# A change to a kernel

A Trainium2 kernel in raw Bass. Each change is traced through the code before it is run; then its result is given, and at the end why.

## The inputs

From the reference program:

~~~python
D_MODEL = 1024
BATCH = 1
SEQ = 512
DEPTH = 2
N_MIXERS = 2
HEAD_DIM = 64
A_Q_HEADS = 12
A_KV_HEADS = 4
A_GROUP = A_Q_HEADS // A_KV_HEADS
WINDOW = 128
BLOCK = 128
SPAN = BLOCK + 2 * WINDOW
B_HEADS = 12
GRID_W = 64
NB_ROWS_MAX = 8
NB_COLS = 16
MEM_HEADS = 4
MEM_LEN = 256
N_BUCKETS = 32
MAX_DISTANCE = 128
D_FF = -(-8 * D_MODEL // (3 * 256)) * 256
RMS_EPS = 1e-6
A_IN = (A_Q_HEADS + 2 * A_KV_HEADS + MEM_HEADS) * HEAD_DIM
B_IN = (3 * B_HEADS + MEM_HEADS) * HEAD_DIM
MIX_WIDTH = (A_Q_HEADS + MEM_HEADS) * HEAD_DIM
NEG = -1e30
DEPTH_2 = 1
DIL_GROUPS = ((128, 1), (512, 4), (2048, 16))
DIL_HEADS_PER_GROUP = 4
N_DIL_HEADS = DIL_HEADS_PER_GROUP * len(DIL_GROUPS)
N_SB_HEADS = 8
DIL_WIDTH = N_DIL_HEADS * HEAD_DIM
DIL_OUT_WIDTH = DIL_HEADS_PER_GROUP * HEAD_DIM
SB_WIDTH = N_SB_HEADS * HEAD_DIM
D_FF_2 = 4 * D_MODEL
NEG_INF = -1e30
IN_COLS = 3 * DIL_WIDTH + 3 * SB_WIDTH + 2 * D_MODEL
_drawn_inputs = setup_inputs
def setup_inputs(seed=0):
    out = dict(first_inputs(seed))
    for name, value in second_inputs(seed + 1).items():
        if name != "x":
            out[name + "_2"] = value
    return out
def setup_inputs(seed=0):
    import zlib
    import numpy as np
    out = dict(_drawn_inputs(seed))
    spreads = {}
    factors = {'sink_a': 8.0,
     'norm_mix_g_2': 8.0,
     'b_gate_2': 8.0,
     'norm_mlp_g_2': 5.097,
     'norm_final_g_2': 2.895}
    for name, (base, spread) in spreads.items():
        noise = np.random.default_rng([zlib.crc32(name.encode()), seed]).standard_normal(out[name].shape)
        drawn = base * np.exp(spread * noise) if base else spread * noise
        out[name] = __import__('jax').numpy.asarray(drawn.astype(out[name].dtype))
    for name, factor in factors.items():
        out[name] = (out[name] * factor).astype(out[name].dtype)
    return out
~~~

## The kernel

This version passes the check below. Parts that the changes do not touch are left out, as marked.

~~~python
import math
from contextlib import ExitStack
import numpy as np
import concourse.bass as bass
from concourse import mybir
P = 128
D = 1024
S = 512
DC = D // P
HD = 64
MEM = 256
FF = 2816
FC = FF // P
GRID = 64
# ... lines 15 to 18 left out
N_SB = 8
# ... lines 20 to 23 left out
    def __init__(self, loops, tiles, width=S):
        self.loops, self.tiles, self.width = loops, tiles, width
        self.units = [u for tile in tiles for u in tile]
        assert loops == 1 or (len(self.units) % 4 == 0 and len(tiles) % 4 == 0)
def program(nc, t, out):
    F32, F32R = mybir.dt.float32, mybir.dt.float32r
    ALU, ACT, AX = mybir.AluOpType, mybir.ActivationFunctionType, mybir.AxisListType
# ... lines 31 to 39 left out
    w_out = [square(t["w_out"][0]), square(t["w_out"][1])]
# ... lines 41 to 57 left out
    with ExitStack() as ctx:
        at = [(nc.sbuf_base + 31) // 32 * 32]
        def place(name, shape, dt=F32, offset=None):
            size = 4 * int(np.prod(shape[1:]))
            if offset is None:
                offset = at[0]
                at[0] += (size + 31) // 32 * 32
            return nc.alloc_sbuf_tensor_at(name, shape, dt, offset=offset)
        xT = place("xT", [P, DC, S])
        h_hi = place("h_hi", [P, DC, S], F32R)
        h_lo_at = at[0]
        h_lo = place("h_lo", [P, DC, S], F32R)
# ... lines 70 to 74 left out
        K = 1024
# ... lines 76 to 81 left out
        v_buf = place("v_buf", [P, 4, 768], F32, high)
        prob = place("prob", [P, 3, 1280], F32, high + 12 * K)
# ... lines 84 to 90 left out
        f_in_big = place("f_in_big", [P, DC, S], F32, low)
        y_buf = place("y_buf", [P, DC, S], F32, low)
        bias = place("bias", [P, 2, 1280])
# ... lines 94 to 99 stand in the diff
        col = place("col", [P, 4])
        col_mem = place("col_mem", [P, 2])
        mk = place("mk", [P, 2, 2, MEM])
        mv = place("mv", [P, 2, 2, 256])
        ident = place("ident", [P, P])
# ... lines 105 to 108 left out
        zero_bias = place("zero_bias", [P, MEM])
        grid_mask = place("grid_mask", [P, GRID])
        gains = place("gains", [P, N_GAINS])
# ... lines 112 to 120 stand in the diff
        toeplitz = place("toeplitz", [N_HEADS, S], F32, high + 17 * K)
        assert at[0] <= nc.sbuf_usable_end, at[0]
        ps = [ctx.enter_context(nc.psum_tensor(f"bank{i}", [P, 512], F32)) for i in range(8)]
        def sem(name):
            return ctx.enter_context(nc.semaphore(name))
        w_loaded = [sem(f"w_loaded{i}") for i in range(4)]
        w_hi_done, w_split, unit_done = sem("w_hi_done"), sem("w_split"), sem("unit_done")
        acc_read_act, merged = sem("acc_read_act"), sem("merged")
        consts_in, mem_in, table_in = sem("consts_in"), sem("mem_in"), sem("table_in")
        x_in = [sem("x_in0"), sem("x_in1")]
        consts_set = sem("consts_set")
        sq_done, sq_pooled, sq_summed = sem("sq_done"), sem("sq_pooled"), sem("sq_summed")
        ln_done, rstd_done, col_ready, col_read = sem("ln_done"), sem("rstd_done"), sem("col_ready"), sem("col_read")
        h_hi_done, h_ready = sem("h_hi_done"), sem("h_ready")
        x_ready, t_pool, t_dve = sem("x_ready"), sem("t_pool"), sem("t_dve")
        acc_read_dve = sem("acc_read_dve")
        act_done, prod_done, a_hi_done, a_ready = sem("act_done"), sem("prod_done"), sem("a_hi_done"), sem("a_ready")
        table_mm, table_set, table_out = sem("table_mm"), sem("table_set"), sem("table_out")
# ... lines 139 to 145 stand in the diff
        l_set, l_masked, c_ready, a_exp = sem("l_set"), sem("l_masked"), sem("c_ready"), sem("a_exp")
        y_ready, y_out = sem("y_ready"), sem("y_out")
        ON_PE = [True, True, False, True, False, True, False, True, False, True, False, False]
        summed_before = [sum(DC if pe else 1 for pe in ON_PE[:n]) for n in range(len(ON_PE) + 1)]
        pooled_before = [2 + (DC - 1) * sum(not pe for pe in ON_PE[:n]) for n in range(len(ON_PE) + 1)]
# ... lines 151 to 156 left out
        def job(head, qtile, q_chunk, half, pieces, vs, o, first, last, head_no):
            j = Job()
            j.head, j.qtile, j.q, j.half = head, qtile, q_chunk, half
            j.pieces, j.vs, j.o, j.first, j.last, j.head_no = pieces, vs, o, first, last, head_no
            j.width = sum(p["width"] for p in pieces)
            return j
        def rows(half):
            return slice(64 * half, 64 * half + 64)
        def mem_jobs(layer, head_no):
            jobs = []
            for m in range(4):
                half, c = m % 2, m // 2
# ... lines 169 to 175 stand in the diff
            return jobs
        def window_jobs():
            jobs = []
            for h in range(N_HEADS):
                half, c, kv, slot = h % 2, h // 2, h // 3, h % 2
                for i in range(4):
                    lo_t, hi_t = max(0, i - 1), min(3, i + 1)
                    keys = P * (hi_t - lo_t + 1)
                    if hi_t == i + 1:
                        b0, first_key, sink = 1 + P * (lo_t - i + 1), 0, keys
                    else:
                        b0, first_key, sink = 0, 1, 0
# ... lines 188 to 195 stand in the diff
            return jobs + mem_jobs(0, N_HEADS)
        def grid_jobs():
            jobs = []
            for h in range(N_HEADS):
                half, c, slot = h % 2, h // 2, h % 2
                for i in range(4):
# ... lines 202 to 208 stand in the diff
            return jobs + mem_jobs(1, N_HEADS)
        def dilated_jobs():
            jobs = []
            for s in range(4):
                half, slot = s % 2, s % 2
                for i in range(4):
                    pieces, vs, col = [], [], 0
                    for g in range(3):
                        c = (4 * g + s) // 2
                        lo_t = max(0, i - 1) if g == 0 else 0
                        keys = P * (i + 1 - lo_t)
                        b0 = P * (lo_t + 3 - i) + (-256 if g == 0 else 256 + 512 * (g - 1))
                        pieces.append(dict(k=k2_buf[rows(half), c, P * lo_t:P * lo_t + keys],
# ... lines 222 to 234 stand in the diff
        @block.sync
        def _(sp):
            for half in range(2):
                part = slice(4 * half, 4 * half + 4)
                sp.dma_start(xT[:, part, :], t["xT"][:, part, :]).then_inc(x_in[half], 16)
            unit = [0]
            def load(base, per_pass, q, j, src, size):
# ... lines 242 to 244 left out
                sp.dma_start(w_raw[:, u % 4, :size], src).then_inc(w_loaded[u % 4], 16)
            def dense(st):
                n = len(st.units)
                def body(q):
                    for j, (src, _, chunks) in enumerate(st.units):
                        load(unit[0], n, q, j, src(q).rearrange("p c j -> p (c j)"), chunks * P)
                if st.loops == 1:
                    body(0)
                else:
                    with sp.Fori(0, st.loops) as q:
                        body(q)
                unit[0] += n * st.loops
            def values(w, groups):
                for g in range(groups):
                    for half in range(2):
                        load(unit[0], 0, 0, 0, w[g][half].rearrange("p c j -> p (c j)"), DC * P)
                        unit[0] += 1
# ... lines 262 to 363 left out
        def _(act):
# ... lines 365 to 385 left out
            def dense(st, read=lambda q, k, done: None, more=True):
                n, base = len(st.units), unit[0]
                def body(q, skip=0):
                    j = 0
                    for k, tile in enumerate(st.tiles):
                        for _ in tile:
                            last = j == n - 1
                            if (more or not last) and j >= skip:
                                size = DC * P if last else st.units[j + 1][2] * P
                                w_hi_of(base, n, q, j + 1, size)
                            j += 1
                        read(q, k, base + n * q + j)
                first = 0
                if st.loops == 1 or ahead[0] > base + 1:
                    body(0, ahead[0] - base - 1)
                    first = 1
                if first < st.loops:
                    with act.Fori(first, st.loops) as q:
                        body(q)
                unit[0] += n * st.loops
                ahead[0] = unit[0] + 1
                side[0] += 1
            def values(groups, read):
                for g in range(groups):
                    for _ in range(2):
                        w_hi_of(unit[0], 0, 0, 1, DC * P)
                        unit[0] += 1
                    ahead[0] = unit[0] + 1
                    read(g, unit[0])
                    side[0] += 1
            def bank(k):
                return ps[4 * (side[0] % 2) + k % 4]
# ... lines 418 to 425 left out
            def squares(n, c, slot, src, width=S):
                square(n, c, src)
                nc.scalar.activation(sq[:, slot, :width], src, ACT.Square).then_inc(sq_done, 1)
            def lead(n, c, slot, src, dst, gain, width=S):
                nc.scalar.activation(dst, src, ACT.Copy, scale=gains[:, bass.ds(gain, 1)]).then_inc(h_hi_done, 1)
                squares(n, c, slot, src, width)
            def statistic(n, dst, width=S, b=0):
# ... lines 433 to 437 left out
                total = ps[4 * ((side[0] + 1) % 2) + b]
                nc.scalar.activation(dst[:, :width], total[:, :width], ACT.Ln, bias=eps[:, 0:1],
                                     scale=1.0 / D).then_inc(ln_done, 1)
                act.wait_ge(ln_done, n + 1)
                nc.scalar.activation(dst[:, :width], dst[:, :width], ACT.Exp, scale=-0.5).then_inc(rstd_done, 1)
            def read_f(n, f, gain):
                def read(q, k, done):
                    act.wait_ge(unit_done, done)
                    c = 4 * q + k
                    squares(n, c, k % 2, bank(k)[:, :])
                    nc.scalar.activation(chunk(f, c), bank(k)[:, :], ACT.Copy,
                                         scale=gains[:, bass.ds(c + gain, 1)]).then_inc(acc_read_act, 1)
                return read
            def columns(k_at, dst, n):
                def read(q, k, done):
                    if k == k_at:
                        cols[0] += 1
                        act.wait_ge(col_ready, cols[0])
                        nc.scalar.activation(dst[:, :n], ps[4 * ((side[0] + 1) % 2) + 2][:, :n], ACT.Copy).then_inc(col_read, 1)
                        if n == 4 and cols[0] == 1:
                            cols[0] += 1
                            act.wait_ge(col_ready, cols[0])
                            nc.scalar.activation(col_mem[:, :], ps[4 * ((side[0] + 1) % 2) + 3][:, :2],
                                                 ACT.Copy).then_inc(col_read, 1)
                return read
# ... lines 463 to 478 stand in the diff
                        if d >= 2:
                            act.wait_ge(pv_done, pv[0] + d - 1)
                        buf = pt_buf(d)
                        tile = 0
                        for p in j.pieces:
                            w = p["keys"]
                            act.wait_ge(t_ready, pieces[0] + 1)
                            nc.scalar.activation(buf[:, tile:tile + w], ps[4 + pieces[0] % 2][:, :w],
# ... lines 487 to 500 stand in the diff
            act.wait_ge(consts_in, 96)
            act.wait_ge(consts_set, 3)
            for c in range(DC):
                if c % 4 == 0:
                    act.wait_ge(x_in[c // 4], 16)
                lead(0, c, c % 2, xT[:, c, :], h_hi[:, c, :], G_MIX_PRE + c)
# ... lines 507 to 512 left out
            def mem_values(layer):
                def read(g, done):
                    act.wait_ge(unit_done, done)
                    for kt in range(2):
                        nc.scalar.activation(mv[:, layer, kt, :], bank(kt)[:, :256], ACT.Copy,
                                             scale=col_mem[:, kt:kt + 1]).then_inc(acc_read_act, 1)
                return read
            def read_values(g, done):
                act.wait_ge(unit_done, done)
# ... lines 522 to 535 stand in the diff
                if k % 2 == 0:
                    act.wait_ge(acc_read_dve, n_dve[0] + 4 * q + k + 1)
                    nc.scalar.activation(act_out[:, p, :], act_out[:, p, :], ACT.Silu).then_inc(act_done, 1)
                else:
                    act.wait_ge(prod_done, n_prod[0] + pair + 1)
                    nc.scalar.copy(chunk(a_hi, pair), raw[:, p, :]).then_inc(a_hi_done, 1)
            for layer in range(2):
                if layer:
                    for c in range(DC):
                        act.wait_ge(x_ready, n_x[0] - DC + c + 1)
                        lead(5, c, c % 2, xT[:, c, :], h_hi[:, c, :], G_MIX_PRE + 8 + c)
                    split_ahead()
                    statistic(5, rstd)
                dense((proj_a, proj_b)[layer], columns(4, col, 4))
                n_dve[0] += (6 + 8 + 2, 14)[layer]
                if layer == 0:
                    dense(mem_k[0])
                    values(1, mem_values(0))
                    n_dve[0] += 2
                    n_act[0] += 2
                    act.wait_ge(unit_done, unit[0])
# ... lines 557 to 564 stand in the diff
                    n_dve[0] += 2
                    n_act[0] += 2
                softmax_jobs(attention[layer], h_hi)
                for inner in range(2):
                    n = 2 + 4 * layer + 2 * inner
                    act.wait_ge(sq_summed, summed_before[n])
                    dense((w_out, down)[inner][layer], read_f(n, (f_in_big, f_in_h)[inner],
                                                              (G_MIX_POST, G_FFN_POST)[inner] + 8 * layer))
                    n_act[0] += DC
# ... lines 574 to 590 left out
            pt_buf = lambda d: (pt0_2, pt1)[d % 2]
# ... lines 592 to 663 left out
        def _(dve):
# ... lines 665 to 674 left out
            def dense(st, read=lambda q, k, done: None, more=True):
                n, base = len(st.units), unit[0]
                def body(q, skip=0):
                    j = 0
                    for k, tile in enumerate(st.tiles):
                        for _ in tile:
                            last = j == n - 1
                            if (more or not last) and j >= skip:
                                w_lo_of(base, n, q, j + 1, DC * P if last else st.units[j + 1][2] * P)
                            j += 1
                        read(q, k, base + n * q + j)
                first = 0
                if st.loops == 1 or ahead[0] > base + 1:
                    body(0, ahead[0] - base - 1)
                    first = 1
                if first < st.loops:
                    with dve.Fori(first, st.loops) as q:
                        body(q)
                unit[0] += n * st.loops
                ahead[0] = unit[0] + 1
                side[0] += 1
            def values(groups):
                for _ in range(2 * groups):
                    w_lo_of(unit[0], 0, 0, 1, DC * P)
                    unit[0] += 1
                ahead[0] = unit[0] + 1
                side[0] += groups
            def bank(k):
                return ps[4 * (side[0] % 2) + k % 4]
            def chunk(tensor, c):
                return tensor[:, bass.ds(c, 1), :].rearrange("p o s -> p (o s)")
            def trail(c, src, dst_hi, dst_lo, gain):
                dve.wait_ge(h_hi_done, n_h[0] + c + 1)
                nc.vector.scalar_tensor_tensor(dst_lo, src, gains[:, bass.ds(gain, 1)], dst_hi.bitcast(F32),
                                               ALU.mult, ALU.subtract).then_inc(h_ready, 1)
            def add_normed(n, f, gain):
                dve.wait_ge(rstd_done, n + 1)
                for c in range(DC + 1):
                    if c < DC:
# ... lines 714 to 716 left out
                        else:
                            nc.vector.tensor_tensor(f[:, c, :], f[:, c, :], rstd[:, :], ALU.mult).then_inc(t_dve, 1)
                            n_td[0] += 1
                            dve.wait_ge(t_dve, n_td[0])
                        nc.vector.tensor_tensor(xT[:, c, :], xT[:, c, :], f[:, c, :], ALU.add).then_inc(x_ready, 1)
                    if c:
                        trail(c - 1, xT[:, c - 1, :], h_hi[:, c - 1, :], h_lo[:, c - 1, :], gain + c - 1)
# ... lines 724 to 729 left out
            def read_qk(q_tiles, dst):
                def read(q, k, done):
                    dve.wait_ge(unit_done, done)
                    scale = HD ** -0.5 if k in q_tiles else 1.0
                    nc.vector.scalar_tensor_tensor(dst(k), bank(k)[:, :], scale, rstd[:, :], ALU.mult,
                                                   ALU.mult).then_inc(acc_read_dve, 1)
# ... lines 736 to 742 stand in the diff
                            dve.wait_ge(bias_in[j.slot], 16 * bias_loads(j))
                            if phase[0] < 2:
                                dve.wait_ge(bias_set, bias_sets(j))
                        if s >= 3:
                            dve.wait_ge(t_ready, turned(jobs, s - 3))
                        for k, p in enumerate(j.pieces):
                            dve.wait_ge(s_ready, masked[0] + 1)
                            if k:
                                dve.wait_ge(s_masked, masked[0])
                            start = low_stat[:, s % 4, k - 1:k] if k else BIG
                            nc.vector.tensor_tensor_reduce(
                                out=prob[:, s % 3, p["at"]:p["at"] + p["width"]],
                                in0=ps[masked[0] % 4][:, :p["width"]], in1=p["bias"], scale=-1.0,
# ... lines 756 to 789 stand in the diff
                return (6 * 0 + j.head // 2 + 1, 6 + 2 * (j.head // 2 + 1), 18 + j.head // 2 + 1)[phase[0]]
            def bias_sets(j):
                return (2 * (j.head + 1), 24 + j.head + 1)[phase[0]]
            dve.wait_ge(table_mm, 1)
            nc.vector.tensor_tensor(toeplitz[:, :], ps[0][:N_HEADS, :], window[:, :], ALU.add).then_inc(table_set, 1)
# ... lines 795 to 797 left out
            for c in range(DC):
                trail(c, xT[:, c, :], h_hi[:, c, :], h_lo[:, c, :], G_MIX_PRE + c)
# ... lines 800 to 805 left out
            def read_proj_a(q, k, done):
                if 6 <= k < 8:
                    dve.wait_ge(unit_done, done)
                    for kv in range(2):
                        for half in range(2):
                            nc.vector.tensor_tensor(k_buf[rows(half), 2 * (k - 6) + kv, :], bank(k)[rows(kv), :],
                                                    rstd[rows(kv), :], ALU.mult).then_inc(acc_read_dve, 1)
                else:
                    read_qk(range(10), lambda k: q_buf[:, k if k < 6 else k - 2, :])(q, k, done)
            def read_mem_k(layer):
                def read(q, k, done):
                    dve.wait_ge(unit_done, done)
                    nc.vector.tensor_tensor(mk[:, layer, k, :], bank(k)[:, :MEM], rstd_mem[:, :],
                                            ALU.mult).then_inc(acc_read_dve, 1)
# ... lines 820 to 947 left out
        def _(pe):
# ... lines 949 to 952 left out
            def bank(k):
                return ps[4 * (side[0] % 2) + k % 4]
# ... lines 955 to 970 left out
            def dense(st, rhs, reads, wait_rhs=None, first_sems=(), on_chunk=None, hooks=None):
                n, base = len(st.units), unit[0]
                begin_side()
                for s, v in first_sems:
                    pe.wait_ge(s, v)
                def body(q):
                    j = 0
                    for k, tile in enumerate(st.tiles):
                        if k >= 4:
                            s, b, per, i = reads[k - 4]
                            pe.wait_ge(s, b + per * q + i + 1)
                        elif not isinstance(q, int):
                            s, b, per, i = reads[(len(st.tiles) - 4 + k) % len(reads)]
                            pe.wait_ge(s, b + per * q - per + i + 1)
                        acc = bank(k)[:, :st.width]
                        steps = [(x, c) for x, (_, _, m) in enumerate(tile) for c in range(m)]
                        for at_, (x, c) in enumerate(steps):
                            if c == 0:
                                u = base + j
                                pe.wait_ge(w_split, base + n * q + j + 1)
                            chunk = tile[x][1] + c
                            if wait_rhs is not None and k == 0 and isinstance(q, int):
                                wait_rhs(chunk)
                            hi, lo = rhs(chunk)
                            cols = slice(P * c, P * c + P)
                            w1, w2 = w_hi[:, u % 2, cols], w_lo[:, u % 2, cols]
                            end = at_ == len(steps) - 1
                            mm(acc, w1, hi, start=at_ == 0, stop=False)
                            mm(acc, w1, lo, start=False, stop=False)
                            last = mm(acc, w2, hi, start=False, stop=end)
                            if c == tile[x][2] - 1:
                                last.then_inc(unit_done, 1)
                                j += 1
                            if on_chunk and k == 0 and isinstance(q, int):
                                on_chunk(chunk)
                        if hooks and isinstance(q, int) and k in hooks:
                            hooks[k]()
                first = 0
                if st.loops == 1 or on_chunk or hooks:
                    body(0)
                    first = 1
                if first < st.loops:
                    with pe.Fori(first, st.loops) as q:
                        body(q)
                unit[0] += n * st.loops
            def act_reads(k, per=None):
                return [(acc_read_act, n_act[0], per or k, i) for i in range(k)]
            def values(groups, hi, lo, tiles, reads_per_group):
                for g in range(groups):
                    begin_side()
                    for half in range(2):
                        u = unit[0]
                        pe.wait_ge(w_split, u + 1)
                        for c in range(4):
                            cols = slice(256 * c, 256 * c + 256)
                            w1, w2 = w_hi[:, u % 2, cols], w_lo[:, u % 2, cols]
                            for kt in range(tiles):
                                keys = slice(P * kt, P * kt + P)
                                a1, a2 = hi[:, 4 * half + c, keys], lo[:, 4 * half + c, keys]
                                acc = bank(kt)[:, :256]
                                mm(acc, a1, w1, start=half == 0 and c == 0, stop=False)
                                mm(acc, a1, w2, start=False, stop=False)
                                last = mm(acc, a2, w1, start=False, stop=half == 1 and c == 3)
                        last.then_inc(unit_done, 1)
                        unit[0] += 1
                    end_side(act=reads_per_group)
# ... lines 1037 to 1044 left out
            def add_pooled(n):
# ... lines 1046 to 1050 left out
                mm(stat_bank()[:, :], ones[:, :], sq[:, 1, :], start=False, stop=True).then_inc(sq_summed, 1)
                n_norm[0] += 1
            def turn_rms(n, src, tiles, b):
                def turn():
                    pe.wait_ge(rstd_done, n + 1)
                    for kt in range(tiles):
                        last = mm(stat_bank(b)[:, kt:kt + 1], src[:, P * kt:P * kt + P], ident[:, 0:1],
                                  start=True, stop=True)
                    last.then_inc(col_ready, 1)
                    n_col[0] += 1
                return turn
            def wait_h(c):
                pe.wait_ge(h_ready, n_h[0] - DC + c + 1)
# ... lines 1064 to 1070 stand in the diff
                            if scored[0] >= 4:
                                pe.wait_ge(s_masked, scored[0] - 3)
                            acc = ps[scored[0] % 4]
                            f, w = p["first_key"], p["keys"]
                            q = p.get("q", j.q)
                            last = mm(acc[:, f:f + w], q, p["k"], start=True, stop=True)
                            if p["sink"] is not None:
                                last = mm(acc[:, p["sink"]:p["sink"] + 1], q, zero_bias[rows(j.half), 0:1],
                                          start=True, stop=True)
                            last.then_inc(s_ready, 1)
                            scored[0] += 1
# ... lines 1082 to 1089 stand in the diff
                            at_ = p["at"] + p["first_key"]
                            for kt in range(p["keys"] // P):
                                last = nc.tensor.transpose(ps[4 + turned[0] % 2][:, P * kt:P * kt + P],
                                                           prob[:, d % 3, at_ + P * kt:at_ + P * kt + P], ident[:, :])
                            last.then_inc(t_ready, 1)
                            turned[0] += 1
                    d = s - S_LAG_V
                    if 0 <= d < n:
# ... lines 1098 to 1112 stand in the diff
            pe.wait_ge(consts_set, 3)
            pe.wait_ge(sq_pooled, 2)
            pe.wait_ge(table_set, 1)
            def h(c):
                return h_hi[:, c, :], h_lo[:, c, :]
# ... lines 1118 to 1129 left out
            for layer in range(2):
# ... lines 1131 to 1133 left out
                reads = [(acc_read_dve, n_dve[0], 0, sum(counts[:i + 1]) - 1) for i in range(len(counts))]
                dense((proj_a, proj_b)[layer], h, reads, wait_h, on_chunk=lambda c: add_square(n, c),
                      hooks={0: mem_stat, 3: turn_both} if layer == 0 else {3: turn_rms(n, rstd, 4, 2)})
                end_side(dve=sum(counts))
                if layer == 0:
                    n_h[0] += DC
# ... lines 1140 to 1146 stand in the diff
                    end_side(dve=2)
# ... lines 1148 to 1154 stand in the diff
                n_h[0] += DC
                dense(gate_up[layer], h, dve_reads(4), wait_h, on_chunk=lambda c: add_square(n + 1, c))
                n_a[0] += FC
                end_side(dve=2 * FC)
                dense(down[layer], a, act_reads(4), first_sems=[(a_ready, n_a[0])])
# ... lines 1160 to 1163 left out
            dense(proj_dil, h, dve_reads(12), wait_h, on_chunk=lambda c: add_square(9, c),
                  hooks={3: turn_rms(9, rstd, 4, 2)})
# ... lines 1166 to 1172 stand in the diff
            wait_reads((n_act[0], n_dve[0], n_x[0]))
            for s in range(N_SB + 2):
                if s < N_SB:
                    z = [ps[3 * (s % 2) + b] for b in range(3)]
                    c, r = s // 2, rows(s % 2)
                    if s >= 2:
                        pe.wait_ge(a_exp, 3 * (s - 1))
                    for b, kts in enumerate(((0,), (1, 3), (2,))):
                        for kt in kts:
                            _, col, _ = STICK[kt]
                            last = mm(z[b][:, col:col + S - P * kt], k2_buf[r, c, P * kt:P * kt + P],
                                      q_buf[r, c, P * kt:], start=kt != 3, stop=False, skip_group_check=True)
                        last.then_inc(z_ready, 1)
                e = s - 1
                if 0 <= e < N_SB:
# ... lines 1188 to 1190 left out
                    for b, kts in enumerate(((0,), (1, 3), (2,))):
                        for kt in kts:
                            _, col, at_ = STICK[kt]
                            mm(z[b][:, col:col + S - P * kt], neg_tri[:, :], L[:, at_:at_ + S - P * kt],
                                      start=False, stop=False, skip_group_check=True)
                            for later in range(kt + 1, 4):
                                w = S - P * later
                                first = col + P * (later - kt)
                                src = STICK[later][2]
                                mm(z[b][:, first:first + w], neg_ones[:, :], L[:, src:src + w],
                                          start=False, stop=False, skip_group_check=True)
                            last = mm(z[b][:, col:col + P], ident[:, :], unseen[:, :], start=False, stop=False,
                                      skip_group_check=True)
                        last.then_inc(c_ready, 1)
                e = s - 2
                if e >= 0:
# ... lines 1207 to 1220 stand in the diff
            begin_side()
            with pe.Fori(0, DC) as q:
                for k, tile in enumerate(gates.tiles):
# ... lines 1224 to 1227 left out
                    for c in range(chunks):
                        hi, lo = gates_rhs(k)(tile[0][1] + c)
                        w1, w2 = w_hi[:, u % 2, P * c:P * c + P], w_lo[:, u % 2, P * c:P * c + P]
                        mm(bank(k)[:, :], w1, hi, start=c == 0, stop=False)
                        mm(bank(k)[:, :], w1, lo, start=False, stop=False)
                        last = mm(bank(k)[:, :], w2, hi, start=False, stop=c == chunks - 1)
                    last.then_inc(unit_done, 1)
# ... lines 1235 to 1239 left out
            dense(w_out2, a, x_reads(), first_sems=[(a_ready, n_a[0])])
            end_side(x=DC)
            n_h[0] += DC
            for hf in range(2):
# ... lines 1244 to 1249 left out
                for st in mlp_out[hf]:
                    dense(st, a, x_reads(), first_sems=[(a_ready, n_a[0])])
# ... lines 1252 to 1263 left out
def _constants():
    rel = np.arange(512) - 255
    window = np.where(np.abs(rel) <= 128, 0.0, NEG).astype(np.float32)
    col = np.arange(GRID)
# ... lines 1268 to 1273 left out
    for head in range(12):
# ... lines 1275 to 1327 left out
        "w_out": np.stack([_tiles(x["w_out"][i]) for i in range(2)]),
# ... lines 1329 to 1341 left out
def kernel(**inputs):
# ... lines 1343 to 1348 left out
    t["table_scratch"] = nc.dram_tensor("table_scratch", [12, P, 512], f32, kind="Internal").ap()
# ... lines 1350 to 1354 left out
~~~

## The check

Each version is built for the chip and then run in the instruction-level simulator with its race detector on. The run must end, and the outputs must be finite and agree with the reference within bounds. A version can fail by a data race, a semaphore race, a deadlock, NaN or inf, wrong values, a read of memory that it has not written, or a refusal by the build. The simulator fills memory that was never written with NaN and refuses most reads of bytes that still belong to an earlier tile.

## Change 1, to the kernel above

~~~diff
--- before.py
+++ after.py
@@ -94,6 +94,7 @@
         sq = place("sq", [P, 2, S])
         raw = place("raw", [P, 2, S])
         act_out = place("act_out", [P, 2, S])
+        o_tok = act_out[:, 0, :].rearrange("p (t c) -> p t c", t=4)
         sq_sum = place("sq_sum", [P, S])
         rstd = place("rstd", [P, S])
         rstd_mem = place("rstd_mem", [P, MEM])
@@ -112,9 +113,9 @@
         sinks = place("sinks", [P, N_HEADS])
         eps = place("eps", [P, 1])
         low_stat = place("low_stat", [P, 4, 4])
-        sums = place("sums", [P, 4, 4])
-        den = place("den", [P, 4])
-        rden = place("rden", [P, 4])
+        sums = place("sums", [P, 2, 4, 3])
+        den = place("den", [P, 2, 4])
+        rden = place("rden", [P, 2, 4])
         one_hot = place("one_hot", [32, S], F32, high + 12 * K)
         table = place("table", [32, N_HEADS], F32, high + 14 * K)
         window = place("window", [N_HEADS, S], F32, high + 15 * K)
@@ -139,7 +140,7 @@
         bias_in = [sem("bias_in0"), sem("bias_in1")]
         bias_set = sem("bias_set")
         s_ready, s_masked, p_exp = sem("s_ready"), sem("s_masked"), sem("p_exp")
-        den_done, rden_done, p_ready = sem("den_done"), sem("rden_done"), sem("p_ready")
+        den_done, rden_done, o_scaled, o_turned = sem("den_done"), sem("rden_done"), sem("o_scaled"), sem("o_turned")
         t_ready, pt_copied, pv_done = sem("t_ready"), sem("pt_copied"), sem("pv_done")
         o_hi_done, o_ready = sem("o_hi_done"), sem("o_ready")
         z_ready, z_abs, e_done, l_done = sem("z_ready"), sem("z_abs"), sem("e_done"), sem("l_done")
@@ -169,7 +170,7 @@
                 for i in range(4):
                     piece = dict(k=mk[rows(half), layer, c, :], bias=zero_bias[:, :], width=MEM,
                                  keys=MEM, first_key=0, sink=None, at=0)
-                    vs = [mv[:, layer, kt, P * c:P * c + P] for kt in range(2)]
+                    vs = [mv[:, layer, kt, HD * m:HD * m + HD] for kt in range(2)]
                     jobs.append(job(N_HEADS + m, i, q_buf[rows(half), 6 + c, P * i:P * i + P], half,
                                     [piece], vs, (6 + c, half), i == 0, i == 3, head_no + m))
                     jobs[-1].slot = None
@@ -188,8 +189,7 @@
                     piece = dict(k=k_buf[rows(half), kv, P * lo_t:P * lo_t + keys],
                                  bias=bias[:, slot, b0:b0 + keys + 1], width=keys + 1, keys=keys,
                                  first_key=first_key, sink=sink, at=0)
-                    vs = [v_buf[:, kt, :512].rearrange("p (k c) -> p k c", k=4)[:, kv, :]
-                          for kt in range(lo_t, hi_t + 1)]
+                    vs = [v_buf[:, kt, HD * kv:HD * kv + HD] for kt in range(lo_t, hi_t + 1)]
                     jobs.append(job(h, i, q_buf[rows(half), c, P * i:P * i + P], half, [piece], vs,
                                     (c, half), i == 0, i == 3, h))
                     jobs[-1].slot = slot
@@ -202,7 +202,7 @@
                     b0 = (6 - 2 * i) * GRID
                     piece = dict(k=k_buf[rows(half), c, :], bias=bias[:, slot, b0:b0 + S], width=S,
                                  keys=S, first_key=0, sink=None, at=0)
-                    vs = [v_buf[:, kt, P * c:P * c + P] for kt in range(4)]
+                    vs = [v_buf[:, kt, HD * h:HD * h + HD] for kt in range(4)]
                     jobs.append(job(h, i, q_buf[rows(half), c, P * i:P * i + P], half, [piece], vs,
                                     (c, half), i == 0, i == 3, h))
                     jobs[-1].slot = slot
@@ -222,13 +222,14 @@
                                            q=q_buf[rows(half), c, P * i:P * i + P],
                                            bias=bias[:, slot, b0:b0 + keys], width=keys, keys=keys,
                                            first_key=0, sink=None, at=col))
-                        vs += [v_buf[:, kt, P * c:P * c + P] for kt in range(lo_t, i + 1)]
+                        v = HD * (4 * g + s)
+                        vs += [v_buf[:, kt, v:v + HD] for kt in range(lo_t, i + 1)]
                         col += keys
                     jobs.append(job(s, i, None, half, pieces, vs, (s // 2, half), i == 0, i == 3, s))
                     jobs[-1].slot = slot
             return jobs
         attention = [window_jobs(), grid_jobs(), dilated_jobs()]
-        S_LAG_T, S_LAG_V = 2, 3
+        S_LAG_T, S_LAG_V, S_LAG_O = 2, 3, 4
         STICK = {0: (0, 0, 0), 1: (1, 0, 512), 3: (1, 384, 896), 2: (2, 0, 1024)}
         STICK_BANKS = [(0, 512), (512, 512), (1024, 256)]
         block = ctx.enter_context(nc.Block())
@@ -463,16 +464,19 @@
             cols = [0]
             def softmax_jobs(jobs, o_hi):
                 n = len(jobs)
-                for s in range(n + S_LAG_V):
+                for s in range(n + S_LAG_O):
                     if s < n:
                         j = jobs[s]
                         masked[0] += len(j.pieces)
                         act.wait_ge(s_masked, masked[0])
+                        head = heads[0] + j.head_no
+                        if j.first and head >= 2:
+                            act.wait_ge(rden_done, head - 1)
                         top = low_stat[:, s % 4, len(j.pieces) - 1:len(j.pieces)]
                         for k, p in enumerate(j.pieces):
                             part = prob[:, s % 3, p["at"]:p["at"] + p["width"]]
                             nc.scalar.activation(part, part, ACT.Exp, bias=top, scale=-1.0,
-                                                 accum_out=sums[:, s % 4, k:k + 1]).then_inc(p_exp, 1)
+                                                 accum_out=sums[:, head % 2, j.qtile, k:k + 1]).then_inc(p_exp, 1)
                     d = s - S_LAG_T
                     if 0 <= d < n:
                         j = jobs[d]
@@ -487,14 +491,14 @@
                                                  ACT.Copy).then_inc(pt_copied, 1)
                             tile += w
                             pieces[0] += 1
-                    d = s - S_LAG_V
-                    if 0 <= d < n and jobs[d].last:
-                        j = jobs[d]
-                        act.wait_ge(pv_done, pv[0] + d + 1)
-                        r = rows(j.half)
-                        nc.scalar.copy(o_hi[r, j.o[0], :], ps[6 + j.head_no % 2][r, :]).then_inc(o_hi_done, 1)
+                    d = s - S_LAG_O
+                    if d >= 0 and jobs[d].last and jobs[d].half:
+                        pairs[0] += 1
+                        act.wait_ge(o_turned, pairs[0])
+                        nc.scalar.copy(o_hi[:, jobs[d].o[0], :], ps[7][:, :]).then_inc(o_hi_done, 1)
                 pv[0] += n
-            masked, pieces, pv = [0], [0], [0]
+                heads[0] += jobs[-1].head_no + 1
+            masked, pieces, pv, heads, pairs = [0], [0], [0], [0], [0]
             pt_buf = lambda d: (pt0, pt1)[d % 2]
             w_hi_of(0, 0, 0, 0, DC * P)
             ahead[0] = 1
@@ -522,14 +526,6 @@
                 for kt in range(4):
                     nc.scalar.activation(v_buf[:, kt, 256 * g:256 * g + 256], bank(kt)[:, :256], ACT.Copy,
                                          scale=col[:, kt:kt + 1]).then_inc(acc_read_act, 1)
-            def read_values_twice(g, done):
-                act.wait_ge(unit_done, done)
-                for kt in range(4):
-                    src = bank(kt)[:, :256].rearrange("p (k c) -> p k c", c=HD)
-                    dst = v_buf[:, kt, :512].rearrange("p (k h c) -> p k h c", h=2, c=HD)
-                    for half in range(2):
-                        nc.scalar.activation(dst[:, :, half, :], src, ACT.Copy,
-                                             scale=col[:, kt:kt + 1]).then_inc(acc_read_act, 1)
             def read_gate(q, k, done):
                 p = k // 2
                 pair = 2 * q + p
@@ -557,8 +553,8 @@
                     for c in range(DC):
                         nc.scalar.activation(mh_hi[:, c, :], memT[:, c, :], ACT.Copy,
                                              scale=gains[:, G_MEM + 8 + c:G_MEM + 9 + c]).then_inc(h_hi_done, 1)
-                values((1, 3)[layer], (read_values_twice, read_values)[layer])
-                n_act[0] += (8, 12)[layer]
+                values((1, 3)[layer], read_values)
+                n_act[0] += (4, 12)[layer]
                 if layer == 0:
                     dense(mem_k[1])
                     values(1, mem_values(1))
@@ -736,7 +732,7 @@
                 return read
             def softmax_jobs(jobs, o_hi, o_lo):
                 n = len(jobs)
-                for s in range(n + S_LAG_V):
+                for s in range(n + S_LAG_O):
                     if s < n:
                         j = jobs[s]
                         if j.slot is not None and j.first:
@@ -756,34 +752,41 @@
                                 scalar=start, op0=ALU.add, op1=ALU.min,
                                 accum_out=low_stat[:, s % 4, k:k + 1]).then_inc(s_masked, 1)
                             masked[0] += 1
-                    d = s - 1
-                    if 0 <= d < n:
-                        j = jobs[d]
-                        expd[0] += len(j.pieces)
-                        dve.wait_ge(p_exp, expd[0])
-                        i, m = d % 4, len(j.pieces)
-                        total = sums[:, i, 0:1]
-                        if m > 1:
-                            nc.vector.tensor_reduce(den[:, i:i + 1], sums[:, i, :m], axis=AX.X, op=ALU.add).then_inc(den_done, 1)
-                            dens[0] += 1
-                            dve.wait_ge(den_done, dens[0])
-                            total = den[:, i:i + 1]
-                        nc.vector.reciprocal(rden[:, i:i + 1], total).then_inc(rden_done, 1)
-                        rdens[0] += 1
-                        dve.wait_ge(rden_done, rdens[0])
-                        part = prob[:, d % 3, :j.width]
-                        nc.vector.tensor_scalar(part, part, rden[:, i:i + 1], None, ALU.mult).then_inc(p_ready, 1)
                     d = s - S_LAG_V
                     if 0 <= d < n and jobs[d].last:
                         j = jobs[d]
+                        i, m = heads[0] % 2, len(j.pieces)
+                        dve.wait_ge(p_exp, exps[0] + sum(len(x.pieces) for x in jobs[:d + 1]))
+                        total = sums[:, i, :, 0]
+                        if m > 1:
+                            nc.vector.tensor_reduce(den[:, i, :], sums[:, i, :, :m], axis=AX.X,
+                                                    op=ALU.add).then_inc(den_done, 1)
+                            dens[0] += 1
+                            dve.wait_ge(den_done, dens[0])
+                            total = den[:, i, :]
+                        nc.vector.reciprocal(rden[:, i, :], total).then_inc(rden_done, 1)
+                        heads[0] += 1
+                        dve.wait_ge(rden_done, heads[0])
+                        dve.wait_ge(pv_done, pv[0] + d + 1)
+                        if heads[0] > 2:
+                            dve.wait_ge(o_turned, (heads[0] - 1) // 2)
+                        mine = slice(HD * j.half, HD * j.half + HD)
+                        acc = ps[6][:, :].rearrange("p (t c) -> p t c", t=4)
+                        nc.vector.tensor_tensor(o_tok[:, :, mine], acc[:, :, mine],
+                                                rden[:, i, :].rearrange("p (t o) -> p t o", o=1)
+                                                .to_broadcast([P, 4, HD]), ALU.mult).then_inc(o_scaled, 1)
+                    d = s - S_LAG_O
+                    if d >= 0 and jobs[d].last and jobs[d].half:
+                        c = jobs[d].o[0]
                         o_count[0] += 1
                         dve.wait_ge(o_hi_done, o_count[0])
-                        r = rows(j.half)
-                        nc.vector.tensor_tensor(o_lo[r, j.o[0], :], ps[6 + j.head_no % 2][r, :],
-                                                o_hi[r, j.o[0], :].bitcast(F32), ALU.subtract).then_inc(o_ready, 1)
+                        nc.vector.tensor_tensor(o_lo[:, c, :], ps[7][:, :], o_hi[:, c, :].bitcast(F32),
+                                                ALU.subtract).then_inc(o_ready, 1)
+                pv[0] += n
+                exps[0] += sum(len(j.pieces) for j in jobs)
                 pieces0[0] += sum(len(j.pieces) for j in jobs)
                 phase[0] += 1
-            masked, expd, dens, rdens, o_count, pieces0, phase = [0], [0], [0], [0], [0], [0], [0]
+            masked, exps, dens, heads, pv, o_count, pieces0, phase = [0], [0], [0], [0], [0], [0], [0], [0]
             def turned(jobs, s):
                 return pieces0[0] + sum(len(j.pieces) for j in jobs[:s + 1])
             def bias_loads(j):
@@ -1064,7 +1067,7 @@
             def softmax_jobs(jobs, pt_buf):
                 wait_reads((n_act[0], n_dve[0], n_x[0]))
                 n = len(jobs)
-                for s in range(n + S_LAG_V):
+                for s in range(n + S_LAG_O):
                     if s < n:
                         j = jobs[s]
                         for p in j.pieces:
@@ -1082,8 +1085,8 @@
                     d = s - S_LAG_T
                     if 0 <= d < n:
                         j = jobs[d]
-                        ready[0] += 1
-                        pe.wait_ge(p_ready, ready[0])
+                        ready[0] += len(j.pieces)
+                        pe.wait_ge(p_exp, ready[0])
                         for p in j.pieces:
                             if turned[0] >= 2:
                                 pe.wait_ge(pt_copied, turned[0] - 1)
@@ -1098,15 +1101,25 @@
                         j = jobs[d]
                         copied[0] += len(j.pieces)
                         pe.wait_ge(pt_copied, copied[0])
-                        if j.first:
-                            if j.head_no >= 2:
-                                pe.wait_ge(o_ready, heads[0] + j.head_no - 1)
-                        acc = ps[6 + j.head_no % 2][:, P * j.qtile:P * j.qtile + P]
+                        head = heads[0] + j.head_no
+                        if j.first and head >= 2:
+                            pe.wait_ge(o_scaled, head - 1)
+                        col = P * j.qtile + HD * j.half
                         for x, v in enumerate(j.vs):
-                            last = mm(acc, v, pt_buf(d)[:, P * x:P * x + P], start=x == 0, stop=x == len(j.vs) - 1)
+                            last = mm(ps[6][:, col:col + HD], pt_buf(d)[:, P * x:P * x + P], v, start=x == 0,
+                                      stop=x == len(j.vs) - 1)
                         last.then_inc(pv_done, 1)
+                    d = s - S_LAG_O
+                    if d >= 0 and jobs[d].last and jobs[d].half:
+                        pe.wait_ge(o_scaled, heads[0] + jobs[d].head_no + 1)
+                        if outs[0]:
+                            pe.wait_ge(o_ready, outs[0])
+                        for i in range(4):
+                            last = nc.tensor.transpose(ps[7][:, P * i:P * i + P], o_tok[:, i, :], ident[:, :])
+                        last.then_inc(o_turned, 1)
+                        outs[0] += 1
                 heads[0] += jobs[-1].head_no + 1
-            scored, ready, turned, copied, heads = [0], [0], [0], [0], [0]
+            scored, ready, turned, copied, heads, outs = [0], [0], [0], [0], [0], [0]
             pe.wait_ge(table_in, 48)
             mm(ps[0][:N_HEADS, :], table[:, :], one_hot[:, :], start=True, stop=True).then_inc(table_mm, 1)
             pe.wait_ge(consts_in, 96)
@@ -1140,7 +1153,7 @@
                     dense(mem_k[0], mh, dve_reads(2), wait_h)
                     end_side(dve=2)
                     values(1, mh_hi, mh_lo, 2, 2)
-                values((1, 3)[layer], h_hi, h_lo, 4, (8, 4)[layer])
+                values((1, 3)[layer], h_hi, h_lo, 4, 4)
                 if layer == 0:
                     n_h[0] += DC
                     dense(mem_k[1], mh, dve_reads(2), wait_h)
@@ -1148,7 +1161,7 @@
                     values(1, mh_hi, mh_lo, 2, 2)
                 softmax_jobs(attention[layer], lambda d: (pt0, pt1)[d % 2])
                 n = 2 + 4 * layer
-                dense(w_out[layer], h, act_reads(4), first_sems=[(o_ready, heads[0])])
+                dense(w_out[layer], h, act_reads(4), first_sems=[(o_ready, outs[0])])
                 end_side(act=DC)
                 add_pooled(n)
                 n_x[0] += DC
@@ -1166,7 +1179,7 @@
             end_side(dve=12)
             values(3, h_hi, h_lo, 4, 4)
             softmax_jobs(attention[2], lambda d: (pt0_2, pt1)[d % 2])
-            pe.wait_ge(o_ready, heads[0])
+            pe.wait_ge(o_ready, outs[0])
             dense(proj_sb, h, dve_reads(8))
             end_side(dve=8)
             values(2, h_hi, h_lo, 4, 4)
@@ -1207,14 +1220,14 @@
                     A = (prob[:, 2, :], pt1[:, :])[e % 2]
                     pe.wait_ge(a_exp, 3 * (e + 1))
                     if e >= 2:
-                        pe.wait_ge(o_ready, heads[0] + e - 1)
+                        pe.wait_ge(o_ready, outs[0] + e - 1)
                     for kt in range(4):
                         src = STICK[kt][2]
                         last = mm(ps[6 + e % 2][:, P * kt:], v_buf[:, kt, P * (e // 2):P * (e // 2) + P],
                                   A[:, src:src + S - P * kt], start=kt == 0, stop=kt == 3, skip_group_check=True)
                     last.then_inc(pv_done, 1)
-            heads[0] += N_SB
-            pe.wait_ge(o_ready, heads[0])
+            outs[0] += N_SB
+            pe.wait_ge(o_ready, outs[0])
             def gates_rhs(q_tile):
                 return h if q_tile < 2 else (lambda c: (o2_hi[:, c, :], o2_lo[:, c, :]))
             base = unit[0]
~~~

### Trace

1. Hunks in order.
- `o_tok`: a [P,4,128] view of `act_out[:, 0, :]`.
- `sums` becomes [P,2,4,3]; `den` and `rden` become [P,2,4].
- `p_ready` is removed; `o_scaled` and `o_turned` are added.
- `vs` become 64-column slices in all four job lists; `S_LAG_O = 4`.
- Act: longer loop, new `rden_done` wait, sums indexed by head parity and qtile, one copy of `ps[7]` per pair.
- `read_values_twice` is removed; layer 0 reads 4.
- Dve: normalisation per head, `ps[6]` into `o_tok`; `o_lo` from `ps[7]` per pair.
- Pe: transposes wait on `p_exp`; value matmuls go into `ps[6]` with operands swapped; transposes of `o_tok` go into `ps[7]`; `outs` replaces `heads` in the `o_ready` waits.

2. Values. `read_values` with g=0 writes `v_buf[:, kt, 0:256]`. Window jobs read `HD*kv`, kv≤3, up to column 256, all written. Grid: h=11 gives 704:768 of 768. Dilated: g=2, s=3 gives 704:768. Memory: m=3 gives 192:256 of `mv`. Four `acc_read_act` increments match `n_act += 4` and `values(..., 4, 4)`.

3. Sums. Act writes `sums[:, head%2, qtile, k]`; dve reads all four qtiles after `p_exp` reaches the pieces through job d, so every element read is written. Can head h overwrite head h-2 early? `act.wait_ge(rden_done, head - 1)` means reciprocals 0..h-2 are complete. Dve issues head h-2's reciprocal at s=4h-5+3=4h-2, before it masks job 4h, so no cycle forms. Act's `head` runs 0..15, 16..31, 32..35, and dve's `heads[0]` counts the same way. `rden[:, i]` is rewritten at head h after being read by the multiply of head h-2. Dve has waited `pv_done` for head h-1's last job only if h≥1, and pe's first job of head h waits `o_scaled`; the direct order comes in step 6.

4. `prob` slots. Pe transposes job d after `p_exp` covers its pieces. Dve rewrites slot s%3 after `t_ready` for job s-3, which follows that Exp. With `p_ready` gone, no other user remains.

5. `ps[6]` layout. Job d writes columns `P*qtile + HD*half`. Head 0 (jobs 0-3) writes 0:64, 128:192, 256:320, 384:448. Head 1 (jobs 4-7) writes 64:128, 192:256 and so on. All 128 partitions are written, since the stationary operand has 128 columns. Each group opens with `start=True` and closes before the next, so clearing the bank's bits leaves finished data intact, as the Trainium skill's PSUM page states for `first_mm`. In the passing code the heads alternated between `ps[6]` and `ps[7]`; now both parities share one bank.

6. Is dve's read of `ps[6]` ordered against pe's next writes into that bank? Dve, head 0, at s=6: `dve.wait_ge(pv_done, pv[0] + d + 1)` is 4, then `tensor_tensor(o_tok[:, :, mine], acc[:, :, mine], ...)` reads columns 0:64 of each tile on all partitions, and increments `o_scaled` to 1. Pe at s=7 handles d=4, head 1, first job. Its waits in that trip, besides a weaker `pt_copied` ≥ 4 before the transposes:
- `pt_copied` ≥ 5, from act's copy of job 4, issued at act's s=6.
- `if j.first and head >= 2`: head is 1, so no `o_scaled` wait.
- Scoring of job 7: `s_masked` ≥ 7-3 = 4, masks of jobs 0..3.
- Transposes of job 5: `p_exp` ≥ 6, which needs act's Exp of job 5, which needs `s_masked` 6, dve's s=5.
- The output block at s=7 (d=3) has `half` 0 and is skipped.

Act's copy of job 4 follows its Exp of job 6, which waits `s_masked` ≥ 7. Dve issues that mask at the start of s=6, before the `ps[6]` read of the same trip. So none of pe's waits depends on the read. Pe writes `ps[6][:, 64:128]` upon `pt_copied` 5 while dve is released by `pv_done` 4, the matmul group just before. The two are unordered and close in time.

7. Middle and last trips. Head 2 (job 8, pe s=11) waits `o_scaled` ≥ 1, but pe at s=11 runs its value block before the output block for d=7, which is where `o_scaled` ≥ 2 is awaited. So job 8's matmuls into 0:64 are unordered with dve's read for head 1 (columns 64:128). The wait `head - 1` covers only head-2, the same columns. For head 15 (job 60) the wait is 14, against head 14's read that gives 15. The pattern holds on every head inside a call. The columns are disjoint, but the Trainium skill's PSUM page states that a TensorE write and a VectorE read in one bank and quadrant collide even at different columns, and that guarding must be by bank. Finding: an unordered bank conflict on `ps[6]`. The wait also closes step 3: `o_scaled` ≥ h-1 precedes head h's `pv_done`, though the reciprocal at head h is issued before that wait; dve's `o_turned` or `o_hi_done` waits and the mask chain through pe carry it: the mask of job 4h+6 waits `s_ready` issued after pe's s=4h+3 wait on `o_scaled`.

8. `o_tok`. Pair 0 transposes after `o_scaled` ≥ 2, both halves written. Dve head 2 has `heads[0]`=3 and waits `o_turned` ≥ 1; head 3 waits (4-1)//2 = 1; head 4 waits 2. Each overwrite follows the previous pair's transposes. The earlier use of `act_out` in `read_gate` ends before the `down` stage that precedes the next attention; some of those lines are left out.

9. `ps[7]`. Pe writes after `o_ready` ≥ `outs[0]`; act copies after `o_turned`; dve reads after `o_hi_done`. The three accesses are chained. The transposes are fp32 [128,128] with `ident`, legal from SBUF. The dve multiply has one PSUM input. Partitions 0-63 hold the even head and 64-127 the odd, matching chunk c.

10. Counts. `d = s - 4` peaks at n-1. `outs` is 8, 16, 18, equal to dve's `o_count`. The stick-breaking stage adds `N_SB` on both; its act and dve lines are left out. Head 15's last job d=63 is scaled at dve s=66, turned at pe s=67, copied at act s=67, with no cycle. Act at s=11 waits `o_turned` 2's predecessor only after issuing the `pt_copied` that pe needs in the same trip.

11. Space grows by about 64 bytes, so the sum is skipped.

12. Weighing. Values, counts and operands appear sound. The one fault is the missing bank-level order between dve's read of `ps[6]` for head h and pe's matmuls for head h+1, absent on every schedule and first met at head 0 against job 4. The check counts a PSUM bank conflict as a data race, so the forecast is a race reported on `ps[6]`.

Verdict before the run: it fails with a data race (chance of passing: 10 in 100).

### Result

The version failed with a data race.

~~~text
PsumBankConflict: PSUM bank conflict (core 0): PE WRITE(bank6) and the earlier DVE READ(bank6) both use PSUM bank 6, partitions 0-31, and nothing orders them: the earlier instruction is DVE instruction #82 and engine PE is only synchronized with DVE instructions through #80.
Prior Instruction I-4193 : DVE TensorTensor wait:S[pv_done]>=4 out=[dt.float32@act_out_72_set:[[1024, 128], [128, 4], [1, 64]]] in=[dt.float32@bank6_set:[[512, 128], [128, 4], [1, 64]], dt.float32@rden_93_set:[[8, 128], [1, 4], [0, 64]]] op=AluOpType.mult  update:S[o_scaled]++1
Current Instruction I-6955 :  PE Matmult wait:S[pt_copied]>=5 out=[dt.float32@bank6_set+64:[[512, 128], [1, 64]]] in=[dt.float32@v_buf_61_set:[[3072, 128], [1, 64]], dt.float32@pt0_64_set:[[1280, 128], [1, 128]]] start_tensor_calc=True stop_tensor_calc=False tile_size=(128, 128) tile_position=(0, 0) 
~~~

## Trying a fix

Steps 6 and 7: DVE #82, the `ps[6]` read after `pv_done` 4, is unordered with PE's write upon `pt_copied` 5; PE knows DVE through #80. Each head's first value matmul needs the previous head's `o_scaled`; that one wait covers the bank, and no bank is free to alternate.

~~~diff
--- before.py
+++ after.py
@@ -1103,6 +1103,6 @@
                         pe.wait_ge(pt_copied, copied[0])
                         head = heads[0] + j.head_no
-                        if j.first and head >= 2:
-                            pe.wait_ge(o_scaled, head - 1)
+                        if j.first and head >= 1:
+                            pe.wait_ge(o_scaled, head)
                         col = P * j.qtile + HD * j.half
                         for x, v in enumerate(j.vs):
~~~

Head h's first matmul now follows the multiplies of heads 0 to h-1, so no DVE read of `ps[6]` is open. The new risk is a deadlock: PE at s=4h+3 waits on DVE's multiply at s=4h+2, which needs only scores and `pv_done` from PE's s=4h+2 and an `o_turned` no later than PE's s=4h-1. No cycle forms. Counts and space stay the same. Left-out lines of the stick-breaking stage could still hide a second fault. Chance of passing: 86 in 100.

The patched version passed the check.

The run confirms that the added order passes the check; the patched version was not run on a chip. The patch cures the fault and gives up the overlap of one head's first value matmul with the previous head's multiply. "needs only scores" is false: `dve.wait_ge(t_ready, turned(jobs, s - 3))` also needs transposes from PE. At s=4h+2 they are those of job 4h-1, issued in PE's s=4h+1, before the new wait, so still no cycle forms. Another place to mend is the allotment: scores over three banks, with the `s_masked` wait adapted, would free one for alternation.

## Why change 1 failed

The deciding rule is in the Trainium skill's PSUM page: two engines that access one bank and quadrant at the same time collide, even on disjoint columns. The original kernel was protected because heads alternated in `ps[6 + j.head_no % 2]` and the `o_ready` wait covered that bank's previous reader.

A chip would be harmed when the two accesses overlap: status 1004 and wrong data read (not run).

The trace in hindsight. Steps 6 and 7 decided it: they named the pair of the message and applied the bank rule.

Step 11 is false in "grows by about 64 bytes": `place` rounds to 32, so `sums` goes from 64 to 96 bytes while `den` and `rden` stay at 32 each, a growth of 32. Step 4's "no other user remains" holds only inside `softmax_jobs`; the stick-breaking stage reads `prob[:, 2, :]`. Step 3 says the direct order for `rden` comes in step 6; it comes at the end of step 7. There the chain through the mask of job 4h+6 does not exist for the last head of a call (head 15 has no job 66); that head is covered by pe's output block at s=59, which waits `o_scaled` ≥ 14 before job 60 is scored.

Steps 8 and 10 rested partly on left-out lines. The patched version keeps the `sums`, `rden`, `o_tok` and `ps[7]` waits unchanged and passed, which settles those doubts for the simulator.

To carry over. When a change packs two alternating matmul outputs into different columns of one PSUM bank, check that the TensorE wait covers the latest reader of that bank and quadrant. A wait kept from the two-bank scheme reaches only the user two turns back.
